# Shared norm-chain semaphores for three RMS norms, and expert dot products taken in two column halves from job 6 on

A Trainium2 kernel in raw Bass, reviewed for correctness before it was run.

## The reference

~~~python
import math
import jax, jax.numpy as jnp
from jax import lax
import numpy as np
D_MODEL = 2048
BATCH = 1
SEQ = 256
DEPTH = 1
SB_HEADS = 8
SB_HEAD_DIM = 128
SB_WIDTH = SB_HEADS * SB_HEAD_DIM
MLA_HEADS = 8
MLA_NOPE_DIM = 128
MLA_ROPE_DIM = 64
MLA_V_DIM = 128
MLA_Q_RANK = 512
MLA_KV_RANK = 256
MLA_WIDTH = MLA_HEADS * MLA_V_DIM
MLA_QK_DIM = MLA_NOPE_DIM + MLA_ROPE_DIM
MIX_WIDTH = SB_WIDTH + MLA_WIDTH
ROPE_THETA = 10000.0
Q_BLOCK = 128
IN_PROJ_WIDTH = 3 * SB_WIDTH + MLA_Q_RANK + MLA_KV_RANK + MLA_ROPE_DIM
IN_SPLITS = [SB_WIDTH, 2 * SB_WIDTH, 3 * SB_WIDTH, 3 * SB_WIDTH + MLA_Q_RANK,
             3 * SB_WIDTH + MLA_Q_RANK + MLA_KV_RANK]
PEER_HEADS = 8
PEER_N_KEYS = 128
PEER_N_EXPERTS = PEER_N_KEYS * PEER_N_KEYS
PEER_QUERY_DIM = 256
PEER_HALF = PEER_QUERY_DIM // 2
PEER_TOPK = 16
PEER_CHUNK = 128
NORM_EPS = 1e-6
kernel_name = "hymba_sba_mla_peer_adaln_block"
def rmsnorm(x, g):
    xf = x.astype(jnp.float32)
    y = xf * lax.rsqrt(jnp.mean(xf * xf, axis=-1, keepdims=True) + NORM_EPS)
    return (y * g.astype(jnp.float32)).astype(x.dtype)
def rope_tables(positions, dtype):
    inv_freq = ROPE_THETA ** (-jnp.arange(0, MLA_ROPE_DIM, 2, dtype=jnp.float32) / MLA_ROPE_DIM)
    ang = positions.astype(jnp.float32)[..., None] * inv_freq
    return jnp.cos(ang).astype(dtype), jnp.sin(ang).astype(dtype)
def apply_rope(x, cos, sin):
    half = x.shape[-1] // 2
    x1, x2 = x[..., :half], x[..., half:]
    return jnp.concatenate([x1 * cos - x2 * sin, x2 * cos + x1 * sin], axis=-1)
def stick_breaking_attention(q, k, v):
    seq = q.shape[1]
    scale = SB_HEAD_DIM ** -0.5
    outs = []
    for blk in range(seq // Q_BLOCK):
        start = blk * Q_BLOCK
        end = start + Q_BLOCK
        z = jnp.einsum('bqhd,bkhd->bhqk', q[:, start:end], k[:, :end]).astype(jnp.float32) * scale
        t_idx = start + jnp.arange(Q_BLOCK)[:, None]
        s_idx = jnp.arange(end)[None, :]
        mask = s_idx < t_idx
        log_one_minus = jnp.where(mask, jax.nn.log_sigmoid(-z), 0.0)
        between = lax.cumsum(log_one_minus, axis=3, reverse=True) - log_one_minus
        weights = jnp.where(mask, jnp.exp(jax.nn.log_sigmoid(z) + between), 0.0)
        outs.append(jnp.einsum('bhqk,bkhd->bqhd', weights.astype(v.dtype), v[:, :end]))
    return jnp.concatenate(outs, axis=1)
def mla_attention(q_nope, q_pe, k_nope, k_pe, v):
    seq = q_nope.shape[1]
    scale = MLA_QK_DIM ** -0.5
    outs = []
    for blk in range(seq // Q_BLOCK):
        start = blk * Q_BLOCK
        end = start + Q_BLOCK
        s = (jnp.einsum('bqhd,bkhd->bhqk', q_nope[:, start:end], k_nope[:, :end])
             + jnp.einsum('bqhr,bkr->bhqk', q_pe[:, start:end], k_pe[:, :end]))
        s = s.astype(jnp.float32) * scale
        t_idx = start + jnp.arange(Q_BLOCK)[:, None]
        s_idx = jnp.arange(end)[None, :]
        s = jnp.where(s_idx <= t_idx, s, -jnp.inf)
        p = jax.nn.softmax(s, axis=-1)
        outs.append(jnp.einsum('bhqk,bkhd->bqhd', p.astype(v.dtype), v[:, :end]))
    return jnp.concatenate(outs, axis=1)
def peer_ffn(h, w_q, keys1, keys2, u_tab, v_tab):
    b, s, d = h.shape
    q = jnp.einsum('bsd,dq->bsq', h, w_q).reshape(b, s, PEER_HEADS, 2, PEER_HALF)
    s1 = jnp.einsum('bshq,hnq->bshn', q[..., 0, :], keys1)
    s2 = jnp.einsum('bshq,hnq->bshn', q[..., 1, :], keys2)
    v1, i1 = lax.top_k(s1, PEER_TOPK)
    v2, i2 = lax.top_k(s2, PEER_TOPK)
    cand = (v1[..., :, None] + v2[..., None, :]).reshape(b, s, PEER_HEADS, PEER_TOPK * PEER_TOPK)
    cand_idx = (i1[..., :, None] * PEER_N_KEYS + i2[..., None, :]).reshape(b, s, PEER_HEADS, PEER_TOPK * PEER_TOPK)
    best, pos = lax.top_k(cand, PEER_TOPK)
    expert_idx = jnp.take_along_axis(cand_idx, pos, axis=-1)
    gates = jax.nn.softmax(best.astype(jnp.float32), axis=-1).astype(h.dtype)
    n_blk = (b * s) // PEER_CHUNK
    hc = h.reshape(n_blk, PEER_CHUNK, d)
    ic = expert_idx.reshape(n_blk, PEER_CHUNK, PEER_HEADS, PEER_TOPK)
    gc = gates.reshape(n_blk, PEER_CHUNK, PEER_HEADS, PEER_TOPK)
    def block_fn(args):
        hx, ix, gx = args
        u = jnp.take(u_tab, ix, axis=0)
        act = jax.nn.gelu(jnp.einsum('chkd,cd->chk', u, hx), approximate=False)
        vv = jnp.take(v_tab, ix, axis=0)
        return jnp.einsum('chk,chkd->cd', gx * act, vv)
    y = lax.map(block_fn, (hc, ic, gc))
    return y.reshape(b, s, d)
def setup_inputs(seed: int = 0) -> dict:
    key = jax.random.key(seed)
    ks = jax.random.split(key, 24)
    f32 = jnp.float32
    D = D_MODEL
    def nrm(k, shape, scale):
        return jax.random.normal(k, shape, f32) * scale
    def gain(k, shape):
        return 1.0 + 0.02 * jax.random.normal(k, shape, f32)
    offset = jax.random.randint(ks[2], (BATCH, 1), 0, 1024, dtype=jnp.int32)
    positions = (offset + jnp.arange(SEQ, dtype=jnp.int32)[None, :]).astype(jnp.int32)
    return {
        "x": nrm(ks[0], (BATCH, SEQ, D), 1.0),
        "c": nrm(ks[1], (BATCH, D), 1.0),
        "positions": positions,
        "w_ada": nrm(ks[3], (DEPTH, D, 6 * D), D ** -0.5),
        "b_ada": nrm(ks[4], (DEPTH, 6 * D), 0.02),
        "norm1_g": gain(ks[5], (DEPTH, D)),
        "w_in": nrm(ks[6], (DEPTH, D, IN_PROJ_WIDTH), D ** -0.5),
        "mla_q_norm_g": gain(ks[7], (DEPTH, MLA_Q_RANK)),
        "w_uq": nrm(ks[8], (DEPTH, MLA_Q_RANK, MLA_HEADS * MLA_QK_DIM), MLA_Q_RANK ** -0.5),
        "mla_kv_norm_g": gain(ks[9], (DEPTH, MLA_KV_RANK)),
        "w_ukv": nrm(ks[10], (DEPTH, MLA_KV_RANK, MLA_HEADS * (MLA_NOPE_DIM + MLA_V_DIM)), MLA_KV_RANK ** -0.5),
        "out_norm_sba_g": gain(ks[11], (DEPTH, SB_WIDTH)),
        "out_norm_mla_g": gain(ks[12], (DEPTH, MLA_WIDTH)),
        "w_o": nrm(ks[13], (DEPTH, MIX_WIDTH, D), MIX_WIDTH ** -0.5),
        "norm2_g": gain(ks[14], (DEPTH, D)),
        "w_peer_q": nrm(ks[15], (DEPTH, D, PEER_HEADS * PEER_QUERY_DIM), D ** -0.5),
        "peer_keys1": nrm(ks[16], (DEPTH, PEER_HEADS, PEER_N_KEYS, PEER_HALF), PEER_HALF ** -0.5),
        "peer_keys2": nrm(ks[17], (DEPTH, PEER_HEADS, PEER_N_KEYS, PEER_HALF), PEER_HALF ** -0.5),
        "peer_u": nrm(ks[18], (DEPTH, PEER_N_EXPERTS, D), D ** -0.5),
        "peer_v": nrm(ks[19], (DEPTH, PEER_N_EXPERTS, D), PEER_HEADS ** -0.5),
        "final_norm_g": gain(ks[20], (D,)),
    }
def reference(x, c, positions, w_ada, b_ada, norm1_g, w_in, mla_q_norm_g, w_uq, mla_kv_norm_g, w_ukv,
              out_norm_sba_g, out_norm_mla_g, w_o, norm2_g, w_peer_q, peer_keys1, peer_keys2,
              peer_u, peer_v, final_norm_g):
    b, s, d = x.shape
    cos, sin = rope_tables(positions, x.dtype)
    c_act = jax.nn.silu(c)
    for l in range(DEPTH):
        mod = (c_act @ w_ada[l] + b_ada[l])[:, None, :]
        sh1, sc1, g1, sh2, sc2, g2 = jnp.split(mod, 6, axis=-1)
        h = rmsnorm(x, norm1_g[l]) * (1.0 + sc1) + sh1
        proj = h @ w_in[l]
        sq, sk, sv, cq, ckv, kr = jnp.split(proj, IN_SPLITS, axis=-1)
        sb_out = stick_breaking_attention(
            sq.reshape(b, s, SB_HEADS, SB_HEAD_DIM),
            sk.reshape(b, s, SB_HEADS, SB_HEAD_DIM),
            sv.reshape(b, s, SB_HEADS, SB_HEAD_DIM)).reshape(b, s, SB_WIDTH)
        q = (rmsnorm(cq, mla_q_norm_g[l]) @ w_uq[l]).reshape(b, s, MLA_HEADS, MLA_QK_DIM)
        q_nope = q[..., :MLA_NOPE_DIM]
        q_pe = apply_rope(q[..., MLA_NOPE_DIM:], cos[:, :, None, :], sin[:, :, None, :])
        kv = (rmsnorm(ckv, mla_kv_norm_g[l]) @ w_ukv[l]).reshape(b, s, MLA_HEADS, MLA_NOPE_DIM + MLA_V_DIM)
        k_nope = kv[..., :MLA_NOPE_DIM]
        v_mla = kv[..., MLA_NOPE_DIM:]
        k_pe = apply_rope(kr, cos, sin)
        mla_out = mla_attention(q_nope, q_pe, k_nope, k_pe, v_mla).reshape(b, s, MLA_WIDTH)
        mixed = jnp.concatenate([rmsnorm(sb_out, out_norm_sba_g[l]),
                                 rmsnorm(mla_out, out_norm_mla_g[l])], axis=-1) @ w_o[l]
        x = x + g1 * mixed
        h2 = rmsnorm(x, norm2_g[l]) * (1.0 + sc2) + sh2
        x = x + g2 * peer_ffn(h2, w_peer_q[l], peer_keys1[l], peer_keys2[l], peer_u[l], peer_v[l])
    return rmsnorm(x, final_norm_g)
_drawn_inputs = setup_inputs
def setup_inputs(seed=0):
    import zlib
    import numpy as np
    out = dict(_drawn_inputs(seed))
    spreads = {}
    factors = {'norm1_g': 3.943,
     'mla_q_norm_g': 8.0,
     'mla_kv_norm_g': 4.349,
     'out_norm_sba_g': 14.246,
     'out_norm_mla_g': 14.623,
     'norm2_g': 10.403,
     'final_norm_g': 8.47}
    for name, (base, spread) in spreads.items():
        noise = np.random.default_rng([zlib.crc32(name.encode()), seed]).standard_normal(out[name].shape)
        drawn = base * np.exp(spread * noise) if base else spread * noise
        out[name] = __import__('jax').numpy.asarray(drawn.astype(out[name].dtype))
    for name, factor in factors.items():
        out[name] = (out[name] * factor).astype(out[name].dtype)
    return out
~~~

## The kernel before

This version passed the check below.

Parts that the change does not touch are left out, as marked.

~~~python
import math
from contextlib import ExitStack
import numpy as np
import concourse.bass as bass
from concourse import mybir
ALU = mybir.AluOpType
ACT = mybir.ActivationFunctionType
AX = mybir.AxisListType
F32 = mybir.dt.float32
F32R = mybir.dt.float32r
I32 = mybir.dt.int32
U32 = mybir.dt.uint32
P = 128
D = 2048
KC = D // P
T = 256
TT = T // P
H = 8
QR, KVR, ROPE, HALF = 512, 256, 64, 32
NK = 128
TOPK = 16
SB_SCALE = 128 ** -0.5
MLA_SCALE = 192 ** -0.5
EPS = 1e-6
NEG = -1e30
NTILES = NK
SLOTS = TT * H * TOPK
QJOBS = TT * H
QUAD = 32
QUADS = P // QUAD
GROUPS = TOPK // QUADS
KB = 1024
HALF_SLOTS = SLOTS // TT
HALF_GROUPS = HALF_SLOTS // QUADS
ALL_GROUPS = SLOTS // QUADS
DENSE = 36
SPARSE = NK - DENSE
PIECE = 4
QUARTER = DENSE // PIECE
BATCH = 8
BATCHES = P // BATCH
def build(nc, x, c, positions, w_ada, b_ada, norm1_g, w_in, mla_q_norm_g, w_uq, mla_kv_norm_g,
# ... lines 43 to 45 left out
    nc_sem = lambda name: ctx.enter_context(nc.semaphore(name))
    BASE = 16512
    A, B, C, E = BASE, BASE + 128 * KB, BASE + 172 * KB, BASE + 196 * KB
# ... lines 49 to 129 left out
    a2c = small("a2c", [P, KC])
    posi = small("posi", [P, TT], I32)
    st = small("st", [P, 16])
    mxd = small("mxd", [P, 2, 8])
    rs_g = small("rs_g", [P, 2 * TT])
    expert = small("expert", [P, TT * H, TOPK], U32)
    gate = small("gate", [P, QJOBS, TOPK])
    gate_sum = small("gate_sum", [P, TT * H])
    hidden = small("hidden", [P, 4, TOPK])
    kept = small("kept", [P, 2, TOPK])
    sparse = small("sparse", [P, TOPK], U32)
    halves = small("halves", [P, TT, 2, H, TOPK])
    iota128 = small("iota128", [P, NK])
    rt = at("rt", e_next[0], [P, 2, H * HALF])
    ident32 = small("ident32", [P, QUAD])
    expert_rows = small("expert_rows", [P, QJOBS, GROUPS, QUADS], U32)
    weight_rows = small("weight_rows", [P, 2, GROUPS, QUADS])
    tk_v = small("tk_v", [P, 3, TOPK])
    tk_i = small("tk_i", [P, 3, TOPK], U32)
# ... lines 149 to 153 left out
    ps = nc.alloc_psum_tensor("ps", [P, 8, 512], F32)
# ... lines 155 to 216 left out
    KH = KC // 2
    EARLY = 2 * KC
    ada_late_loaded = [nc_sem(f"ada_late{b}_loaded") for b in range(3)]
    ada_last_loaded = [nc_sem(f"ada_last{b}_loaded") for b in range(3)]
    LAST_PIECES = 6 * KC - 3
# ... lines 222 to 232 left out
    def ada_sum(k):
# ... lines 234 to 241 left out
        else:
            nc.vector.wait_ge(ada_steps, k - EARLY)
            nc.vector.scalar_tensor_tensor(out=a, in0=piece, scalar=cact[:, kc:kc + 1], in1=a,
                                           op0=ALU.mult, op1=ALU.add).then_inc(ada_steps, 1)
    def ada_sums(lo, hi):
        for k in range(lo, hi):
            ada_sum(k)
# ... lines 249 to 262 left out
    IN_ITEMS = [("cq", 3 * n_in, 512), ("ckv", 3 * n_in + QR, KVR + ROPE),
                ("q0", 0, 512), ("q1", 512, 512), ("k0", n_in, 512), ("k1", n_in + 512, 512),
                ("v0", 2 * n_in, 512), ("v1", 2 * n_in + 512, 512)]
    OPENING = ("cq", "ckv", "q0")
# ... lines 267 to 278 left out
    PAIRS = KC // 2
# ... lines 280 to 308 left out
        plan([f"dw{t}_{b}" for b in range(BATCHES)], [7, 6])
    for n in range(4):
        plan_load(f"w_o{n}", n % 2, halves_read(w_high_read, n, f"w{n}_1_1"))
    for n in range(4):
        plan_load(f"w_pq{n}", n % 2, ((q_half_read, n + 1), unit_read(f"p{2 * n + 1}")))
    x_view = x[0].rearrange("(t p) d -> p t d", p=P)
    VA = [(norm1_g, 0, 16), (norm2_g, 16, 16), (b_ada, 32, 96)]
    VB = [(c, 0, 16), (mla_q_norm_g, 16, 4), (mla_kv_norm_g, 20, 2), (out_norm_sba_g, 22, 8), (out_norm_mla_g, 30, 8), (final_norm_g.unsqueeze(0), 38, 16)]
    inv_freq = (np.float32(10000.0) ** (-np.arange(0, ROPE, 2, dtype=np.float32) / np.float32(ROPE))).astype(np.float32)
    lat_ms, lat_var, lat_std, lat_rstd, lat_normed, kpad_blank, kpad_ready, qpe_ready = map(
        nc_sem, ("lat_ms", "lat_var", "lat_std", "lat_rstd", "lat_normed", "kpad_blank", "kpad_ready", "qpe_ready"))
    h_moved_vec, h_moved_act, h_high, h_low, a1_ready, cact_ready = map(
        nc_sem, ("h_moved_by_vector", "h_moved_by_scalar", "h_high", "h_low", "a1_ready", "cact_ready"))
    wuq_view = w_uq[0].rearrange("(kc p) n -> p kc n", p=P)
    wukv_view = w_ukv[0].rearrange("(kc p) n -> p kc n", p=P)
    wo_view = w_o[0].rearrange("(kc p) n -> p kc n", p=P)
    wpq_view = w_peer_q[0].rearrange("(kc p) n -> p kc n", p=P)
    def group(eng, name, width, kc):
        return loaded(eng, name)[:, 0:kc * width].rearrange("p (kc n) -> p kc n", kc=kc)
    class Pair:
# ... lines 329 to 335 left out
        def chunks(self, columns):
            return columns.rearrange("p (k n) -> p k n", k=2)[:, :, 0:self.width]
        def of(self, part, k, lo=0, n=None):
            return part[:, k, lo:self.width if n is None else lo + n]
        def make_high(self, act, made, read):
# ... lines 341 to 390 left out
    WIDTH = {name: width for name, _, width in IN_ITEMS}
    COL = {name: col for name, col, _ in IN_ITEMS}
    ADA_IN, ADA_OUT = 71, 86
    ada_after = {c: (37 + (c - 4) * 11 // 18, 37 + (c - 3) * 11 // 18) for c in range(4, 22)}
    ada_after.update({c: (48 + (c - 25) * 11 // 15, 48 + (c - 24) * 11 // 15) for c in range(25, 40)})
    JOBS = 2 * H
    neg_abs, log_term, decay_ready, log_weight, weight_exp, weights_ready = map(
        nc_sem, ("neg_abs", "log_term", "decay_ready", "log_weight", "weight_exp", "weights_ready"))
    row_max, row_exp, probs_ready, squares_ready, squares_summed, x2_loaded = map(
        nc_sem, ("row_max", "row_exp", "probs_ready", "squares_ready", "squares_summed", "x2_loaded"))
    SCALED, DECAY, WEIGHT = 0, 1, 2
    PROB, PROBT = 0, 1
    def diagonals(ap):
        return ap.rearrange("p (b n) -> p b n", n=P)[:, 0:3:2, :]
    def steps(k, *stages):
        return [(s, k - lag) for lag, s in stages if 0 <= k - lag < JOBS]
    grp_var, grp_std, grp_rstd, x2_mixed, x2_part, x2_squared, x2_var, x2_std, x2_rstd, xs2_act, xs2_vec = map(
        nc_sem, ("grp_var", "grp_std", "grp_rstd", "x2_mixed", "x2_part", "x2_squared", "x2_var", "x2_std",
                 "x2_rstd", "xs2_act", "xs2_vec"))
    mix_high, mix_low = nc_sem("mix_high"), nc_sem("mix_low")
    a2_ready, keys_loaded = map(nc_sem, ("a2_ready", "keys_loaded"))
    def h2_evict(eng, u):
        bank = full(eng, f"h2T{u}")
        for k in range(2):
            ch = 2 * u + k
            if eng is nc.scalar:
                ins = nc.scalar.activation(h2T[:, ch, :], bank[:, T * k:T * k + T], ACT.Identity,
                                           bias=modc[:, SH2 + ch:SH2 + ch + 1], scale=a2c[:, ch:ch + 1])
            else:
                ins = nc.vector.tensor_scalar(h2T[:, ch, :], bank[:, T * k:T * k + T], a2c[:, ch:ch + 1],
                                              modc[:, SH2 + ch:SH2 + ch + 1], ALU.mult, ALU.add)
        empty(ins, f"h2T{u}")
    u_landed = [nc_sem(f"u_rows{b}_landed") for b in range(len(u_rows))]
    v_landed = [nc_sem(f"v_rows{b}_landed") for b in range(len(v_rows))]
    dense_landed = [nc_sem(f"dense_rows{b}_landed") for b in range(2)]
    first_dense_landed = nc_sem("first_dense_rows_landed")
    tail_landed = [nc_sem(f"tail_rows{k}_landed") for k in range(2)]
    groups_used = nc_sem("v_row_groups_used")
    experts_ready, experts_spread, shifted, exponents, gates_ready, dots, activated, weighted, weights_spread, diagonal, summed, ident32_ready = map(
        nc_sem, ("experts_ready", "experts_spread", "shifted", "exponents", "gates_ready", "dots", "activated", "weighted",
                 "weights_spread", "diagonal", "summed", "ident32_ready"))
    one_hots, row_hots, dense_used, dense_summed, dense_taken, dense_added = map(
        nc_sem, ("one_hots", "row_hots", "dense_used", "dense_summed", "dense_taken", "dense_added"))
    y_taken, y_added, y_squared, y_var, y_std, y_rstd, y_done, out_stored = map(
        nc_sem, ("y_taken", "y_added", "y_squared", "y_var", "y_std", "y_rstd", "y_done", "out_stored"))
    LAST = SLOTS - len(u_rows)
    LEAD, LAG = 31, 20
    HOT_KEY, HOT_END = 99, 160
    LEAD_GROUPS, LAG_GROUPS = (HOT_KEY - LEAD) // QUADS, (HOT_END - LAG) // QUADS
    TAIL = SLOTS - TOPK
    TAIL_FREE = 254
    def group_order(g):
        between = HOT_KEY + (g - LEAD_GROUPS) * (HOT_END - HOT_KEY) // (LAG_GROUPS - LEAD_GROUPS)
        return max(QUADS * g + LAG, min(QUADS * g + LEAD, between))
    def gather_key(n):
        if n < 2:
# ... lines 447 to 506 left out
    with nc.Block() as block:
        @block.sync
        def _(sp):
# ... lines 510 to 568 left out
            for t, lo, hi in ((0, 0, 2), (0, 2, 4), (1, 0, 2), (1, 2, 3), (1, 3, 4)):
                sp.wait_ge(y_done, 4 * t + hi)
                sp.dma_start(out_view[:, t, 512 * lo:512 * hi], x2[:, t, 512 * lo:512 * hi]).then_inc(out_stored, 16)
            sp.wait_ge(out_stored, 80)
        @block.gpsimd
        def _(pool):
# ... lines 575 to 602 left out
            pool.wait_ge(a1_ready, 4)
            nc.gpsimd.memset(kpad[:, :, :, :], 0.0).then_inc(kpad_blank, 1)
            opened_read_through(pool, 2, 2)
            for k in range(EARLY, ADA_IN):
# ... lines 607 to 609 left out
            for k in range(ADA_IN + 3, ADA_OUT + 3):
                ada_load(pool, k)
            pool.wait_ge(x2_squared, 8)
            for k in range(LAST_PIECES, 6 * KC):
                ada_load(pool, k)
# ... lines 615 to 620 left out
            def gather_u(n):
                b = n % len(u_rows)
                if n % TOPK == 0:
                    pool.wait_ge(experts_ready, n // TOPK + 1)
                if n == 0:
                    pool.wait_ge(ada_steps, LAST_PIECES - EARLY)
# ... lines 627 to 656 left out
        def _(pe):
# ... lines 658 to 888 left out
            for u in range(8):
                pe.wait_ge(xs2_act, 1 + u // 4)
                pe.wait_ge(xs2_vec, 1 + u // 4)
                bank = take(pe, f"h2T{u}")
                for k in range(2):
# ... lines 894 to 941 left out
            def row_group(g):
# ... lines 943 to 945 left out
                for n in range(QUADS * g, QUADS * g + QUADS):
                    _, landed, count = v_slot(n)
                    pe.wait_ge(landed, count)
                pe.wait_ge(diagonal, QUADS * (g + 1))
                first, last = g % HALF_GROUPS == 0, g % HALF_GROUPS == HALF_GROUPS - 1
                for k in range(4):
# ... lines 952 to 957 left out
                    if last and k < 3:
                        ins.then_inc(summed, 1)
                ins.then_inc(groups_used, 1)
            def tile_scores(i):
# ... lines 962 to 965 left out
                fill(contract(bank[:, 0:T], lambda k: w[:, k, :], lambda k: h2T[:, k, :], KC), f"S{i}")
            def spread_row(name, columns, lo):
                for g in range(4):
                    bank = take(pe, f"{name}{g}")
# ... lines 970 to 973 left out
            def slots_to_partitions(t):
                pe.wait_ge(gates_ready, H * (t + 1))
                bank = take(pe, f"slots{t}")
                for k in range(2):
# ... lines 978 to 1020 left out
        def _(act):
# ... lines 1022 to 1031 left out
            act.wait_ge(row_var, 2)
            nc.scalar.activation(st[:, 2:4], st[:, 2:4], ACT.Sqrt).then_inc(row_std, 1)
            act.wait_ge(row_rstd, 1)
            for t in range(TT):
                nc.scalar.activation(xs[:, t, :], xs[:, t, :], ACT.Copy, scale=st[:, 2 + t:3 + t]).then_inc(xs_scaled, 1)
            act.wait_ge(trig_arg, 1)
            nc.scalar.activation(trig[:, 5:7, :], trig[:, 2:4, :], ACT.Sin).then_inc(trig_ready, 1)
            for u in range(8):
                bank = full(act, f"xT{u}")
                empty(nc.scalar.copy(hT[:, 2 * u:2 * u + 2, :].rearrange("p k t -> p (k t)"), bank), f"xT{u}")
            def latent(t, name, lo, n):
                empty(nc.scalar.copy(lat[:, t, lo:lo + n], full(act, f"{name}_{t}")[:, 0:n]), f"{name}_{t}")
            def heads_out(name, i):
# ... lines 1045 to 1058 left out
            def latent_squares():
                for t in range(TT):
                    copied(act, f"cq_{t}")
                    copied(act, f"ckv_{t}")
                for t in range(TT):
                    for g, (lo, n) in enumerate(((0, QR), (QR, KVR))):
                        if t + g:
                            act_steps.wait(act)
                        ins = nc.scalar.activation(junk[:, 0:n], lat[:, t, lo:lo + n], ACT.Square,
                                                   accum_out=st[:, 4 + 2 * t + g:5 + 2 * t + g])
                        if t + g < 2:
                            act_steps.add(ins)
                ins.then_inc(lat_ms, 1)
            def latent_std():
                act.wait_ge(lat_var, 1)
                nc.scalar.activation(st[:, 4:8], st[:, 4:8], ACT.Sqrt).then_inc(lat_std, 1)
            def latent_normed():
                act.wait_ge(lat_rstd, 1)
                for t in range(TT):
                    act_steps.add(nc.scalar.activation(lat[:, t, 0:QR], lat[:, t, 0:QR], ACT.Copy, scale=st[:, 4 + 2 * t:5 + 2 * t]))
                    nc.scalar.activation(lat[:, t, QR:QR + KVR], lat[:, t, QR:QR + KVR], ACT.Copy,
                                         scale=st[:, 5 + 2 * t:6 + 2 * t]).then_inc(lat_normed, 1)
            for j in range(4):
                act.wait_ge(a1_ready, j + 1)
                for ch in (4 * j + 2, 4 * j + 3):
                    ins = nc.scalar.activation(hT[:, ch, :], hT[:, ch, :], ACT.Identity,
                                               bias=modc[:, SH1 + ch:SH1 + ch + 1], scale=a1c[:, ch:ch + 1])
# ... lines 1086 to 1160 left out
                empty(nc.scalar.activation(m, b[:, 0:T], ACT.Copy, scale=vcB[:, g:g + 1]), f"o{j}")
            for k in range(JOBS + 6):
                for stage, j in steps(k, (5, head_out), (3, second), (0, scaled_scores), (1, first)):
                    stage(j)
            def gate_rows_out():
                for g in range(4):
                    b = full(act, f"gb{g}")
                    empty(nc.scalar.copy(g1b[:, 512 * g:512 * g + 512], b), f"gb{g}")
            def group_std():
                act.wait_ge(grp_var, 1)
                nc.scalar.activation(rs_g[:, :], rs_g[:, :], ACT.Sqrt).then_inc(grp_std, 1)
            def first_group(n, t):
                b = full(act, f"w{n}_0_{t}")
                if n:
                    act.wait_ge(x2_part, 2 * n - 1 + t)
                empty(nc.scalar.activation(tmpo[:, t, :], b, ACT.Copy, scale=rs_g[:, t:t + 1]), f"w{n}_0_{t}")
            def square(m):
                n, t = m // 2, m % 2
                act.wait_ge(x2_part, m + 1)
                if m:
                    act.wait_ge(x2_squared, m)
                nc.scalar.activation(junk2[:, :], x2[:, t, 512 * n:512 * n + 512], ACT.Square,
                                     accum_out=st[:, 8 + 4 * t + n:9 + 4 * t + n]).then_inc(x2_squared, 1)
            for n in range(4):
                for m in range(PAIRS):
                    if n == 0:
                        copied(act, f"o{4 * m + 2 if 2 * m < H else 4 * m + 3 - 2 * H}")
                        if m == PAIRS - 1:
                            act.wait_ge(squares_summed, JOBS)
                        nc.scalar.copy(mix_high_part[:, 2 * m:2 * m + 2, :], mix[:, 2 * m:2 * m + 2, :]).then_inc(mix_high, 2)
                    Pair(f"w_o{n}", PAIRS * n + m, m, wo_high).make_high(act, w_high, w_high_read)
                    if n == 0 and m == 4:
                        group_std()
                        gate_rows_out()
                    if n and m in (0, 1):
                        if n == 1 and m == 0:
                            act.wait_ge(grp_rstd, 1)
                        first_group(n - 1, m)
                    if n and m in (6, 7):
                        square(2 * n - 2 + m - 6)
                    if n == 3 and m in (5, 6):
                        first_group(3, m - 5)
            for u in range(4):
                b = full(act, f"kT{u}")
                empty(nc.scalar.copy(kT[:, 4 * u:4 * u + 4, :].rearrange("p h n -> p (h n)"), b), f"kT{u}")
            square(6)
            square(7)
            act.wait_ge(x2_var, 1)
            nc.scalar.activation(st[:, 2:4], st[:, 2:4], ACT.Sqrt).then_inc(x2_std, 1)
            act.wait_ge(x2_rstd, 1)
            for c in range(2):
                cols = slice(1024 * c, 1024 * c + 1024)
                nc.scalar.activation(xs2[:, 0, cols], x2[:, 0, cols], ACT.Copy, scale=st[:, 2:3]).then_inc(xs2_act, 1)
            act.wait_ge(a2_ready, 1)
            for u in range(0, 8, 2):
                h2_evict(nc.scalar, u)
            def query(u):
                b = full(act, f"p{u}")
                if u >= 2:
# ... lines 1220 to 1223 left out
                empty(nc.scalar.copy(s_all[:, :, 2 * u:2 * u + 2, :], b.rearrange("p (s t n) -> p t s n", s=2, t=TT)), f"sc{u}")
            def token_rows_out(u):
                t, c = u // 4, u % 4
                empty(nc.scalar.copy(h2[:, t, 512 * c:512 * c + 512], full(act, f"h2_{u}")), f"h2_{u}")
            def exponent(q):
                act.wait_ge(shifted, q + 1)
                g = gate[:, q, :]
                nc.scalar.activation(g, g, ACT.Exp, accum_out=gate_sum[:, q:q + 1]).then_inc(exponents, 1)
            def gelu(q):
                act.wait_ge(dots, TOPK * (q + 1))
                d = hidden[:, q % 4, :]
                nc.scalar.activation(d, d, ACT.Gelu).then_inc(activated, 1)
            def last_gelu(m):
                act.wait_ge(dots, TOPK * (QJOBS - 1) + QUADS * (m + 1))
                d = hidden[:, (QJOBS - 1) % 4, QUADS * m:QUADS * m + QUADS]
                nc.scalar.activation(d, d, ACT.Gelu).then_inc(activated, 1)
            def square(t, c):
                act.wait_ge(y_added, 4 * t + c + 1)
                if c:
                    act.wait_ge(y_squared, 4 * t + c)
                nc.scalar.activation(scaled[t][:, 512 * c:512 * c + 512], x2[:, t, 512 * c:512 * c + 512], ACT.Square,
                                     accum_out=st[:, 8 + 4 * t + c:9 + 4 * t + c]).then_inc(y_squared, 1)
            def std(t):
                act.wait_ge(y_var, t + 1)
                nc.scalar.activation(st[:, 2 + t:3 + t], st[:, 2 + t:3 + t], ACT.Sqrt).then_inc(y_std, 1)
            def spread(dst, src):
                for c in range(QUADS):
# ... lines 1251 to 1253 left out
            def spread_experts(q):
                act.wait_ge(experts_ready, q + 1)
                spread(expert_rows[:, q, :, :], expert[:, q, :]).then_inc(experts_spread, 1)
            for u in range(H):
                if u == 4:
# ... lines 1259 to 1278 left out
            def spread_weights(q):
                act.wait_ge(weighted, q + 1)
                spread(weight_rows[:, q % 2, :, :], kept[:, q % 2, :]).then_inc(weights_spread, 1)
            def last_spread(m):
                q = QJOBS - 1
                act.wait_ge(weighted, q + 1 + m)
                for c in range(QUADS):
                    for i in range(QUADS):
                        ins = nc.scalar.copy(weight_rows[QUAD * i:QUAD * i + QUAD, q % 2, m, c:c + 1],
                                             kept[QUAD * c:QUAD * c + QUAD, q % 2, QUADS * m + i:QUADS * m + i + 1])
                ins.then_inc(weights_spread, 1)
            def diagonals_of(g):
                q, m = divmod(g, GROUPS)
                if g == 0:
                    act.wait_ge(ident32_ready, 1)
                if m == 0 or q == QJOBS - 1:
                    act.wait_ge(weights_spread, q + 1 + (m if q == QJOBS - 1 else 0))
                if g >= GROUPS:
                    group_used(act, g - GROUPS)
                for c in range(QUADS):
                    nc.scalar.activation(diag[(QUADS * g + c) % len(diag)][:, :], ident32[:, :], ACT.Copy,
                                         scale=weight_rows[:, q % 2, m, c:c + 1]).then_inc(diagonal, 1)
            def tile_out(i):
                empty(nc.scalar.activation(weight_tile(tile_of(i)), full(act, f"S{i}")[:, 0:T], ACT.Gelu), f"S{i}")
# ... lines 1303 to 1315 left out
            def slots_out(t):
# ... lines 1317 to 1320 left out
                else:
                    act.wait_ge(experts_ready, QJOBS)
                ins = nc.scalar.copy(slot_rows[:, :, :].rearrange("p k t -> p (k t)"), bank[:, 0:3 * P])
                empty(ins, f"slots{t}")
# ... lines 1325 to 1360 left out
        def _(dve):
# ... lines 1362 to 1376 left out
            dve.wait_ge(row_var, 1)
            nc.vector.tensor_scalar(st[:, 2:4], st[:, 0:2], 1.0 / D, EPS, ALU.mult, ALU.add).then_inc(row_var, 1)
            dve.wait_ge(row_std, 1)
            nc.vector.reciprocal(st[:, 2:4], st[:, 2:4]).then_inc(row_rstd, 1)
            for kc in range(7, 10):
                first_step(0, kc)
# ... lines 1383 to 1389 left out
            MAGIC = 1.5 * 2 ** 23
# ... lines 1391 to 1411 left out
                pair = lambda t: t.rearrange("p (s c) -> p s c", s=2)[:, :, 4 * j:4 * j + 4]
                nc.vector.tensor_tensor(pair(modc[:, 0:2 * KC]), pair(first_bank(j)[:, 0:2 * KC]), pair(vcA[:, 32:32 + 2 * KC]),
                                        ALU.add).then_inc(ada_bias, 1)
                dve.wait_ge(ada_bias, j + 1)
                c = slice(4 * j, 4 * j + 4)
                nc.vector.scalar_tensor_tensor(out=a1c[:, c], in0=modc[:, SC1 + 4 * j:SC1 + 4 * j + 4], scalar=1.0,
                                               in1=vcA[:, c], op0=ALU.add, op1=ALU.mult).then_inc(a1_ready, 1)
                dve.wait_ge(a1_ready, j + 1)
            def latent_var():
                dve.wait_ge(lat_ms, 1)
                lm = st[:, 4:8].rearrange("p (t g) -> p g t", g=2)
                step(nc.vector.tensor_scalar(lm[:, 0, :], lm[:, 0, :], 1.0 / QR, EPS, ALU.mult, ALU.add))
                nc.vector.tensor_scalar(lm[:, 1, :], lm[:, 1, :], 1.0 / KVR, EPS, ALU.mult, ALU.add).then_inc(lat_var, 1)
            def latent_rstd():
                dve.wait_ge(lat_std, 1)
                nc.vector.reciprocal(st[:, 4:8], st[:, 4:8]).then_inc(lat_rstd, 1)
            def rope(x1, x2, o1, o2, cs, sn, r1, r2):
                v.add(nc.vector.tensor_tensor(r1, x1, cs, ALU.mult))
                step(nc.vector.tensor_tensor(r2, x2, sn, ALU.mult))
                step(nc.vector.tensor_tensor(o1, r1, r2, ALU.subtract))
                v.add(nc.vector.tensor_tensor(r1, x2, cs, ALU.mult))
                step(nc.vector.tensor_tensor(r2, x1, sn, ALU.mult))
                return nc.vector.tensor_tensor(o2, r1, r2, ALU.add)
            k0 = QR + KVR
            def latent_rope(t):
                if t == 0:
                    dve.wait_ge(trig_ready, 1)
                    dve.wait_ge(kpad_blank, 1)
                cs, sn = cos[:, HALF * t:HALF * t + HALF], sin[:, HALF * t:HALF * t + HALF]
                step(rope(lat[:, t, k0:k0 + HALF], lat[:, t, k0 + HALF:k0 + ROPE],
# ... lines 1442 to 1468 left out
            for n, (name, _, width) in enumerate(IN_ITEMS[3:]):
                for m in range(PAIRS):
# ... lines 1471 to 1483 left out
                    if c == 16:
                        nc.vector.tensor_copy(kpad[:, 1, :, ROPE:P], kpad[:, 0, :, 0:ROPE]).then_inc(kpad_ready, 1)
                    if c == 24:
                        latent_rstd()
# ... lines 1488 to 1491 left out
            for t in range(TT):
# ... lines 1493 to 1503 left out
                copied(dve, f"qpe{t}")
                nc.vector.tensor_tensor(q[:, :, HALF:ROPE], r1, r2, ALU.add).then_inc(qpe_ready, 1)
                dve.wait_ge(qpe_ready, t + 1)
            ada_finish(3)
            ada_sums(64, ADA_IN)
# ... lines 1509 to 1581 left out
            def second_added(t):
# ... lines 1583 to 1586 left out
                copied(dve, f"w3_1_{t}")
                nc.vector.tensor_tensor(x2[:, t, cols], x2[:, t, cols], tmp, ALU.add).then_inc(x2_part, 1)
            def residual(n, t):
                m, cols = 2 * n + t, slice(512 * n, 512 * n + 512)
# ... lines 1591 to 1596 left out
                if m == 0:
                    dve.wait_ge(x2_loaded, 16)
                    copied(dve, "gb3")
                nc.vector.tensor_tensor(tmp, tmp, g1b[:, cols], ALU.mult).then_inc(x2_mixed, 1)
                dve.wait_ge(x2_mixed, m + 1)
                nc.vector.tensor_tensor(x2[:, t, cols], x2[:, t, cols], tmp, ALU.add).then_inc(x2_part, 1)
            def a2_columns():
                ada_finish(4)
# ... lines 1605 to 1608 left out
            ada_sum(next(ada))
            ada_sum(next(ada))
            for n in range(4):
                for m in range(PAIRS):
                    if n == 0:
                        mixed_low(m)
                    Pair(f"w_o{n}", PAIRS * n + m, m, wo_high).make_low(dve, w_high, w_low)
                    if n == 0 and m == 1:
                        dve.wait_ge(squares_summed, JOBS)
                        nc.vector.tensor_scalar(rs_g[:, :], ps[:, 6, 0:2 * TT], 1.0 / (H * P), EPS, ALU.mult, ALU.add).then_inc(grp_var, 1)
                    if n == 0 and m == 5:
                        dve.wait_ge(grp_std, 1)
                        nc.vector.reciprocal(rs_g[:, :], rs_g[:, :]).then_inc(grp_rstd, 1)
                        dve.wait_ge(grp_rstd, 1)
                    if n and m in (4, 5):
                        residual(n - 1, m - 4)
                    if (n, m) in ((1, 0), (1, 1), (1, 2), (1, 6), (1, 7), (2, 0), (2, 1), (2, 6), (2, 7), (3, 0), (3, 1), (3, 2), (3, 3)):
                        ada_sum(next(ada))
                    if n == 3 and m == 6:
                        a2_columns()
                    if n == 3 and m == 7:
                        first_added(0)
                        first_added(1)
            second_added(0)
            second_added(1)
            dve.wait_ge(x2_squared, 8)
            step(nc.vector.reduce_sum(st[:, 0:2], st[:, 8:16].rearrange("p (t n) -> p t n", n=4), AX.X))
            nc.vector.tensor_scalar(st[:, 2:4], st[:, 0:2], 1.0 / D, EPS, ALU.mult, ALU.add).then_inc(x2_var, 1)
            dve.wait_ge(x2_std, 1)
            nc.vector.reciprocal(st[:, 2:4], st[:, 2:4]).then_inc(x2_rstd, 1)
            dve.wait_ge(x2_rstd, 1)
            for c in range(2):
                cols = slice(1024 * c, 1024 * c + 1024)
                nc.vector.tensor_scalar(xs2[:, 1, cols], x2[:, 1, cols], st[:, 3:4], None, ALU.mult).then_inc(xs2_vec, 1)
            dve.wait_ge(a2_ready, 1)
            for u in range(0, 8, 2):
                h2_evict(nc.vector, u + 1)
            def fence():
                nc.vector.drain()
            def top16(part, values, places, src, again):
# ... lines 1649 to 1664 left out
            def places(q):
                nc.vector.tensor_scalar(tk_ab[:, 0, :], tk_i[:, 2, :], 4, None, ALU.logical_shift_right)
                nc.vector.tensor_scalar(tk_ab[:, 1, :], tk_i[:, 2, :], 15, None, ALU.bitwise_and)
                nc.vector.tensor_scalar(gate[:, q, :], tk_v[:, 2, :], tk_v[:, 2, 0:1], None, ALU.subtract).then_inc(shifted, 1)
                fence()
                nc.vector.tensor_copy(tk_f[:, :, :], tk_ab[:, :, :])
# ... lines 1671 to 1681 left out
            def select(q):
# ... lines 1683 to 1685 left out
                nc.vector.scalar_tensor_tensor(out=expert[:, q, :], in0=halves[:, t, 0, h, :], scalar=float(NK), in1=halves[:, t, 1, h, :],
                                               op0=ALU.mult, op1=ALU.add).then_inc(experts_ready, 1)
            RETRIEVAL = 17
            def retrieve(part, q):
# ... lines 1690 to 1700 left out
                    (places, match, pick, select)[part - 13](*((q,) if part in (13, 16) else ()))
            def dot(n):
                b, use = n % len(u_rows), n // len(u_rows)
                q, k = divmod(n, TOPK)
                dve.wait_ge(u_landed[b], 16 * (use + 1))
                if n == 0:
                    copied(dve, "h2_3")
                if n == HALF_SLOTS:
                    copied(dve, "h2_7")
                nc.vector.scalar_tensor_tensor(out=u_rows[b][:, :], in0=u_rows[b][:, :], scalar=1.0, in1=h2[:, q // H, :], op0=ALU.mult,
                                               op1=ALU.mult, accum_out=hidden[:, q % 4, k:k + 1]).then_inc(dots, 1)
            def gates(q):
                dve.wait_ge(exponents, q + 1)
                step(nc.vector.reciprocal(gate_sum[:, q:q + 1], gate_sum[:, q:q + 1]))
                nc.vector.tensor_scalar(gate[:, q, :], gate[:, q, :], gate_sum[:, q:q + 1], None, ALU.mult).then_inc(gates_ready, 1)
            def weights(q):
                d, k = hidden[:, q % 4, :], kept[:, q % 2, :]
                if q >= 2:
                    dve.wait_ge(weights_spread, q - 1)
                v.add(nc.vector.memset(k, 0.0))
                v.add(nc.vector.tensor_scalar(sparse[:, :], halves[:, q // H, 0, q % H, :], float(SPARSE), None, ALU.is_lt))
                dve.wait_ge(gates_ready, q + 1)
                dve.wait_ge(activated, q + 1)
                step(nc.vector.tensor_tensor(d, d, gate[:, q, :], ALU.mult))
                nc.vector.copy_predicated(k, sparse[:, :], d).then_inc(weighted, 1)
            def last_weights(m):
                q, some = QJOBS - 1, slice(QUADS * m, QUADS * m + QUADS)
                d, k = hidden[:, q % 4, some], kept[:, q % 2, some]
                if m == 0:
                    dve.wait_ge(weights_spread, q - 1)
                    dve.wait_ge(weighted, q)
                    v.add(nc.vector.memset(kept[:, q % 2, :], 0.0))
                    v.add(nc.vector.tensor_scalar(sparse[:, :], halves[:, q // H, 0, q % H, :], float(SPARSE), None, ALU.is_lt))
                    dve.wait_ge(gates_ready, q + 1)
                dve.wait_ge(activated, q + 1 + m)
                step(nc.vector.tensor_tensor(d, d, gate[:, q, some], ALU.mult))
                nc.vector.copy_predicated(k, sparse[:, some], d).then_inc(weighted, 1)
            def one_hot(i):
                t, b = divmod(i, BATCHES)
# ... lines 1740 to 1759 left out
            def quarter_added(c):
                cols = slice(512 * c, 512 * c + 512)
                for t in range(TT):
# ... lines 1763 to 1767 left out
                    if c:
                        dve.wait_ge(dense_added, TT * c)
                    nc.vector.tensor_tensor(dense_sums[:, t, :], ps[:, 4 + t, :], g2b[:, cols], ALU.mult).then_inc(dense_taken, 1)
                dve.wait_ge(dense_taken, TT * (c + 1))
                dve.wait_ge(y_added, 4)
                for t in range(TT):
                    nc.vector.tensor_tensor(x2[:, t, cols], x2[:, t, cols], dense_sums[:, t, :], ALU.add).then_inc(dense_added, 1)
            def take_sums(t, c):
                cols = slice(512 * c, 512 * c + 512)
                if c < 3:
                    dve.wait_ge(summed, 3 * t + c + 1)
                else:
                    group_used(dve, HALF_GROUPS * (t + 1) - 1)
                if t == c == 0:
                    copied(dve, "g2b3")
                nc.vector.tensor_tensor(scaled[t][:, cols], ps[:, c, :], g2b[:, cols], ALU.mult).then_inc(y_taken, 1)
            def residual(t, c):
                cols = slice(512 * c, 512 * c + 512)
# ... lines 1786 to 1789 left out
            def variance(t):
                dve.wait_ge(y_squared, 4 * t + 4)
                step(nc.vector.reduce_sum(st[:, t:t + 1], st[:, 8 + 4 * t:12 + 4 * t], AX.X))
                nc.vector.tensor_scalar(st[:, 2 + t:3 + t], st[:, t:t + 1], 1.0 / D, EPS, ALU.mult, ALU.add).then_inc(y_var, 1)
            def normed(t):
                dve.wait_ge(y_std, t + 1)
                nc.vector.reciprocal(st[:, 4 + t:5 + t], st[:, 2 + t:3 + t]).then_inc(y_rstd, 1)
                dve.wait_ge(y_rstd, t + 1)
                for c in range(4):
# ... lines 1799 to 1836 left out
            dve.wait_ge(const_ready, 1)
            nc.vector.reduce_sum(ident32[:, :], ident[:, :].rearrange("p (c j) -> p j c", j=QUAD), AX.X).then_inc(ident32_ready, 1)
            for part in range(RETRIEVAL):
                retrieve(part, 0)
# ... lines 1841 to 1853 left out
_INS = ["x", "c", "positions", "w_ada", "b_ada", "norm1_g", "w_in", "mla_q_norm_g", "w_uq", "mla_kv_norm_g", "w_ukv",
        "out_norm_sba_g", "out_norm_mla_g", "w_o", "norm2_g", "w_peer_q", "peer_keys1", "peer_keys2", "peer_u",
        "peer_v", "final_norm_g"]
def kernel(**inputs):
# ... lines 1858 to 1861 left out
    for name in _INS:
        a = np.ascontiguousarray(inputs[name])
        arrays[f"in_{name}"] = a
        args.append(nc.dram_tensor(f"in_{name}", a.shape, mybir.dt.from_np(a.dtype), kind="ExternalInput").ap())
    u = inputs["peer_u"][0][P * SPARSE:].reshape(DENSE, P, KC, P).transpose(0, 3, 2, 1)
    w = inputs["peer_v"][0][P * SPARSE:].reshape(QUARTER, PIECE, P, 4, 512).transpose(3, 0, 2, 1, 4)
    for name, a in (("dense_u", u), ("dense_v", w)):
        a = np.ascontiguousarray(a).reshape(DENSE, P, D)
        arrays[f"in_{name}"] = a
        args.append(nc.dram_tensor(f"in_{name}", a.shape, mybir.dt.from_np(a.dtype), kind="ExternalInput").ap())
    args.append(nc.dram_tensor("out_0", (1, T, D), F32, kind="ExternalOutput").ap())
# ... lines 1873 to 1876 left out
~~~

## The change

The mean-square, variance, square-root and reciprocal steps of the latent, group and second-residual norms alternate between ScalarE and VectorE. Each chain now counts its steps on one semaphore instead of three or four, which frees semaphores. From query job 6 on, each expert dot product runs as two 1024-column VectorE instructions. The first half accumulates into a new `hidden_half`, the second into `hidden`, and one add per job (one per quad in the last job) joins them before Gelu through the new semaphore `halves_joined`.

~~~diff
--- before.py
+++ after.py
@@ -135,8 +135,9 @@
     expert = small("expert", [P, TT * H, TOPK], U32)
     gate = small("gate", [P, QJOBS, TOPK])
     gate_sum = small("gate_sum", [P, TT * H])
     hidden = small("hidden", [P, 4, TOPK])
+    hidden_half = small("hidden_half", [P, 4, TOPK])
     kept = small("kept", [P, 2, TOPK])
     sparse = small("sparse", [P, TOPK], U32)
     halves = small("halves", [P, TT, 2, H, TOPK])
     iota128 = small("iota128", [P, NK])
@@ -314,10 +315,10 @@
     x_view = x[0].rearrange("(t p) d -> p t d", p=P)
     VA = [(norm1_g, 0, 16), (norm2_g, 16, 16), (b_ada, 32, 96)]
     VB = [(c, 0, 16), (mla_q_norm_g, 16, 4), (mla_kv_norm_g, 20, 2), (out_norm_sba_g, 22, 8), (out_norm_mla_g, 30, 8), (final_norm_g.unsqueeze(0), 38, 16)]
     inv_freq = (np.float32(10000.0) ** (-np.arange(0, ROPE, 2, dtype=np.float32) / np.float32(ROPE))).astype(np.float32)
-    lat_ms, lat_var, lat_std, lat_rstd, lat_normed, kpad_blank, kpad_ready, qpe_ready = map(
-        nc_sem, ("lat_ms", "lat_var", "lat_std", "lat_rstd", "lat_normed", "kpad_blank", "kpad_ready", "qpe_ready"))
+    lat_norm, lat_normed, kpad_blank, kpad_ready, qpe_ready = map(
+        nc_sem, ("lat_norm", "lat_normed", "kpad_blank", "kpad_ready", "qpe_ready"))
     h_moved_vec, h_moved_act, h_high, h_low, a1_ready, cact_ready = map(
         nc_sem, ("h_moved_by_vector", "h_moved_by_scalar", "h_high", "h_low", "a1_ready", "cact_ready"))
     wuq_view = w_uq[0].rearrange("(kc p) n -> p kc n", p=P)
     wukv_view = w_ukv[0].rearrange("(kc p) n -> p kc n", p=P)
@@ -403,11 +404,10 @@
     def diagonals(ap):
         return ap.rearrange("p (b n) -> p b n", n=P)[:, 0:3:2, :]
     def steps(k, *stages):
         return [(s, k - lag) for lag, s in stages if 0 <= k - lag < JOBS]
-    grp_var, grp_std, grp_rstd, x2_mixed, x2_part, x2_squared, x2_var, x2_std, x2_rstd, xs2_act, xs2_vec = map(
-        nc_sem, ("grp_var", "grp_std", "grp_rstd", "x2_mixed", "x2_part", "x2_squared", "x2_var", "x2_std",
-                 "x2_rstd", "xs2_act", "xs2_vec"))
+    grp_norm, x2_mixed, x2_part, x2_squared, x2_norm, xs2_act, xs2_vec = map(
+        nc_sem, ("grp_norm", "x2_mixed", "x2_part", "x2_squared", "x2_norm", "xs2_act", "xs2_vec"))
     mix_high, mix_low = nc_sem("mix_high"), nc_sem("mix_low")
     a2_ready, keys_loaded = map(nc_sem, ("a2_ready", "keys_loaded"))
     def h2_evict(eng, u):
         bank = full(eng, f"h2T{u}")
@@ -425,16 +425,17 @@
     dense_landed = [nc_sem(f"dense_rows{b}_landed") for b in range(2)]
     first_dense_landed = nc_sem("first_dense_rows_landed")
     tail_landed = [nc_sem(f"tail_rows{k}_landed") for k in range(2)]
     groups_used = nc_sem("v_row_groups_used")
-    experts_ready, experts_spread, shifted, exponents, gates_ready, dots, activated, weighted, weights_spread, diagonal, summed, ident32_ready = map(
+    experts_ready, experts_spread, shifted, exponents, gates_ready, dots, activated, weighted, weights_spread, diagonal, summed, ident32_ready, halves_joined = map(
         nc_sem, ("experts_ready", "experts_spread", "shifted", "exponents", "gates_ready", "dots", "activated", "weighted",
-                 "weights_spread", "diagonal", "summed", "ident32_ready"))
+                 "weights_spread", "diagonal", "summed", "ident32_ready", "halves_joined"))
     one_hots, row_hots, dense_used, dense_summed, dense_taken, dense_added = map(
         nc_sem, ("one_hots", "row_hots", "dense_used", "dense_summed", "dense_taken", "dense_added"))
     y_taken, y_added, y_squared, y_var, y_std, y_rstd, y_done, out_stored = map(
         nc_sem, ("y_taken", "y_added", "y_squared", "y_var", "y_std", "y_rstd", "y_done", "out_stored"))
     LAST = SLOTS - len(u_rows)
+    HALVED = 6
     LEAD, LAG = 31, 20
     HOT_KEY, HOT_END = 99, 160
     LEAD_GROUPS, LAG_GROUPS = (HOT_KEY - LEAD) // QUADS, (HOT_END - LAG) // QUADS
     TAIL = SLOTS - TOPK
@@ -1067,14 +1068,14 @@
                         ins = nc.scalar.activation(junk[:, 0:n], lat[:, t, lo:lo + n], ACT.Square,
                                                    accum_out=st[:, 4 + 2 * t + g:5 + 2 * t + g])
                         if t + g < 2:
                             act_steps.add(ins)
-                ins.then_inc(lat_ms, 1)
+                ins.then_inc(lat_norm, 1)
             def latent_std():
-                act.wait_ge(lat_var, 1)
-                nc.scalar.activation(st[:, 4:8], st[:, 4:8], ACT.Sqrt).then_inc(lat_std, 1)
+                act.wait_ge(lat_norm, 2)
+                nc.scalar.activation(st[:, 4:8], st[:, 4:8], ACT.Sqrt).then_inc(lat_norm, 1)
             def latent_normed():
-                act.wait_ge(lat_rstd, 1)
+                act.wait_ge(lat_norm, 4)
                 for t in range(TT):
                     act_steps.add(nc.scalar.activation(lat[:, t, 0:QR], lat[:, t, 0:QR], ACT.Copy, scale=st[:, 4 + 2 * t:5 + 2 * t]))
                     nc.scalar.activation(lat[:, t, QR:QR + KVR], lat[:, t, QR:QR + KVR], ACT.Copy,
                                          scale=st[:, 5 + 2 * t:6 + 2 * t]).then_inc(lat_normed, 1)
@@ -1166,10 +1167,10 @@
                 for g in range(4):
                     b = full(act, f"gb{g}")
                     empty(nc.scalar.copy(g1b[:, 512 * g:512 * g + 512], b), f"gb{g}")
             def group_std():
-                act.wait_ge(grp_var, 1)
-                nc.scalar.activation(rs_g[:, :], rs_g[:, :], ACT.Sqrt).then_inc(grp_std, 1)
+                act.wait_ge(grp_norm, 1)
+                nc.scalar.activation(rs_g[:, :], rs_g[:, :], ACT.Sqrt).then_inc(grp_norm, 1)
             def first_group(n, t):
                 b = full(act, f"w{n}_0_{t}")
                 if n:
                     act.wait_ge(x2_part, 2 * n - 1 + t)
@@ -1193,9 +1194,9 @@
                         group_std()
                         gate_rows_out()
                     if n and m in (0, 1):
                         if n == 1 and m == 0:
-                            act.wait_ge(grp_rstd, 1)
+                            act.wait_ge(grp_norm, 3)
                         first_group(n - 1, m)
                     if n and m in (6, 7):
                         square(2 * n - 2 + m - 6)
                     if n == 3 and m in (5, 6):
@@ -1204,11 +1205,11 @@
                 b = full(act, f"kT{u}")
                 empty(nc.scalar.copy(kT[:, 4 * u:4 * u + 4, :].rearrange("p h n -> p (h n)"), b), f"kT{u}")
             square(6)
             square(7)
-            act.wait_ge(x2_var, 1)
-            nc.scalar.activation(st[:, 2:4], st[:, 2:4], ACT.Sqrt).then_inc(x2_std, 1)
-            act.wait_ge(x2_rstd, 1)
+            act.wait_ge(x2_norm, 1)
+            nc.scalar.activation(st[:, 2:4], st[:, 2:4], ACT.Sqrt).then_inc(x2_norm, 1)
+            act.wait_ge(x2_norm, 3)
             for c in range(2):
                 cols = slice(1024 * c, 1024 * c + 1024)
                 nc.scalar.activation(xs2[:, 0, cols], x2[:, 0, cols], ACT.Copy, scale=st[:, 2:3]).then_inc(xs2_act, 1)
             act.wait_ge(a2_ready, 1)
@@ -1229,13 +1230,16 @@
                 act.wait_ge(shifted, q + 1)
                 g = gate[:, q, :]
                 nc.scalar.activation(g, g, ACT.Exp, accum_out=gate_sum[:, q:q + 1]).then_inc(exponents, 1)
             def gelu(q):
-                act.wait_ge(dots, TOPK * (q + 1))
+                if q < HALVED:
+                    act.wait_ge(dots, TOPK * (q + 1))
+                else:
+                    act.wait_ge(halves_joined, q + 1 - HALVED)
                 d = hidden[:, q % 4, :]
                 nc.scalar.activation(d, d, ACT.Gelu).then_inc(activated, 1)
             def last_gelu(m):
-                act.wait_ge(dots, TOPK * (QJOBS - 1) + QUADS * (m + 1))
+                act.wait_ge(halves_joined, QJOBS - HALVED + m)
                 d = hidden[:, (QJOBS - 1) % 4, QUADS * m:QUADS * m + QUADS]
                 nc.scalar.activation(d, d, ACT.Gelu).then_inc(activated, 1)
             def square(t, c):
                 act.wait_ge(y_added, 4 * t + c + 1)
@@ -1417,15 +1421,15 @@
                 nc.vector.scalar_tensor_tensor(out=a1c[:, c], in0=modc[:, SC1 + 4 * j:SC1 + 4 * j + 4], scalar=1.0,
                                                in1=vcA[:, c], op0=ALU.add, op1=ALU.mult).then_inc(a1_ready, 1)
                 dve.wait_ge(a1_ready, j + 1)
             def latent_var():
-                dve.wait_ge(lat_ms, 1)
+                dve.wait_ge(lat_norm, 1)
                 lm = st[:, 4:8].rearrange("p (t g) -> p g t", g=2)
                 step(nc.vector.tensor_scalar(lm[:, 0, :], lm[:, 0, :], 1.0 / QR, EPS, ALU.mult, ALU.add))
-                nc.vector.tensor_scalar(lm[:, 1, :], lm[:, 1, :], 1.0 / KVR, EPS, ALU.mult, ALU.add).then_inc(lat_var, 1)
+                nc.vector.tensor_scalar(lm[:, 1, :], lm[:, 1, :], 1.0 / KVR, EPS, ALU.mult, ALU.add).then_inc(lat_norm, 1)
             def latent_rstd():
-                dve.wait_ge(lat_std, 1)
-                nc.vector.reciprocal(st[:, 4:8], st[:, 4:8]).then_inc(lat_rstd, 1)
+                dve.wait_ge(lat_norm, 3)
+                nc.vector.reciprocal(st[:, 4:8], st[:, 4:8]).then_inc(lat_norm, 1)
             def rope(x1, x2, o1, o2, cs, sn, r1, r2):
                 v.add(nc.vector.tensor_tensor(r1, x1, cs, ALU.mult))
                 step(nc.vector.tensor_tensor(r2, x2, sn, ALU.mult))
                 step(nc.vector.tensor_tensor(o1, r1, r2, ALU.subtract))
@@ -1614,13 +1618,13 @@
                         mixed_low(m)
                     Pair(f"w_o{n}", PAIRS * n + m, m, wo_high).make_low(dve, w_high, w_low)
                     if n == 0 and m == 1:
                         dve.wait_ge(squares_summed, JOBS)
-                        nc.vector.tensor_scalar(rs_g[:, :], ps[:, 6, 0:2 * TT], 1.0 / (H * P), EPS, ALU.mult, ALU.add).then_inc(grp_var, 1)
+                        nc.vector.tensor_scalar(rs_g[:, :], ps[:, 6, 0:2 * TT], 1.0 / (H * P), EPS, ALU.mult, ALU.add).then_inc(grp_norm, 1)
                     if n == 0 and m == 5:
-                        dve.wait_ge(grp_std, 1)
-                        nc.vector.reciprocal(rs_g[:, :], rs_g[:, :]).then_inc(grp_rstd, 1)
-                        dve.wait_ge(grp_rstd, 1)
+                        dve.wait_ge(grp_norm, 2)
+                        nc.vector.reciprocal(rs_g[:, :], rs_g[:, :]).then_inc(grp_norm, 1)
+                        dve.wait_ge(grp_norm, 3)
                     if n and m in (4, 5):
                         residual(n - 1, m - 4)
                     if (n, m) in ((1, 0), (1, 1), (1, 2), (1, 6), (1, 7), (2, 0), (2, 1), (2, 6), (2, 7), (3, 0), (3, 1), (3, 2), (3, 3)):
                         ada_sum(next(ada))
@@ -1632,12 +1636,12 @@
             second_added(0)
             second_added(1)
             dve.wait_ge(x2_squared, 8)
             step(nc.vector.reduce_sum(st[:, 0:2], st[:, 8:16].rearrange("p (t n) -> p t n", n=4), AX.X))
-            nc.vector.tensor_scalar(st[:, 2:4], st[:, 0:2], 1.0 / D, EPS, ALU.mult, ALU.add).then_inc(x2_var, 1)
-            dve.wait_ge(x2_std, 1)
-            nc.vector.reciprocal(st[:, 2:4], st[:, 2:4]).then_inc(x2_rstd, 1)
-            dve.wait_ge(x2_rstd, 1)
+            nc.vector.tensor_scalar(st[:, 2:4], st[:, 0:2], 1.0 / D, EPS, ALU.mult, ALU.add).then_inc(x2_norm, 1)
+            dve.wait_ge(x2_norm, 2)
+            nc.vector.reciprocal(st[:, 2:4], st[:, 2:4]).then_inc(x2_norm, 1)
+            dve.wait_ge(x2_norm, 3)
             for c in range(2):
                 cols = slice(1024 * c, 1024 * c + 1024)
                 nc.vector.tensor_scalar(xs2[:, 1, cols], x2[:, 1, cols], st[:, 3:4], None, ALU.mult).then_inc(xs2_vec, 1)
             dve.wait_ge(a2_ready, 1)
@@ -1706,10 +1710,22 @@
                 if n == 0:
                     copied(dve, "h2_3")
                 if n == HALF_SLOTS:
                     copied(dve, "h2_7")
-                nc.vector.scalar_tensor_tensor(out=u_rows[b][:, :], in0=u_rows[b][:, :], scalar=1.0, in1=h2[:, q // H, :], op0=ALU.mult,
-                                               op1=ALU.mult, accum_out=hidden[:, q % 4, k:k + 1]).then_inc(dots, 1)
+                if q < HALVED:
+                    parts = [(0, D, hidden)]
+                else:
+                    parts = [(0, D // 2, hidden_half), (D // 2, D, hidden)]
+                for lo, hi, total in parts:
+                    ins = nc.vector.scalar_tensor_tensor(out=u_rows[b][:, lo:hi], in0=u_rows[b][:, lo:hi], scalar=1.0,
+                                                         in1=h2[:, q // H, lo:hi], op0=ALU.mult,
+                                                         op1=ALU.mult, accum_out=total[:, q % 4, k:k + 1])
+                ins.then_inc(dots, 1)
+                some = QUADS if q == QJOBS - 1 else TOPK
+                if q >= HALVED and k % some == some - 1:
+                    dve.wait_ge(dots, n + 1)
+                    d, e = (a[:, q % 4, k + 1 - some:k + 1] for a in (hidden, hidden_half))
+                    nc.vector.tensor_tensor(d, d, e, ALU.add).then_inc(halves_joined, 1)
             def gates(q):
                 dve.wait_ge(exponents, q + 1)
                 step(nc.vector.reciprocal(gate_sum[:, q:q + 1], gate_sum[:, q:q + 1]))
                 nc.vector.tensor_scalar(gate[:, q, :], gate[:, q, :], gate_sum[:, q:q + 1], None, ALU.mult).then_inc(gates_ready, 1)
~~~

## The check

The check is the build for the chip, then a run in the instruction-level simulator with its race detector on. The run must end, and the outputs must be finite and agree with the reference within bounds. The ways it can end:

A. it passes
B. a data race: two accesses to the same memory (SBUF, PSUM or DRAM) that nothing orders, a PSUM bank conflict among them
C. a semaphore race: a wait that different increments can meet, or an increment or clear that is not ordered with a wait and can change what the wait sees
D. deadlock or hang: instructions wait on each other for ever, whether the build finds the cycle, the simulator stops, or the run times out
E. NaN or inf turns up in an output or on the way
F. wrong values: finite, but they differ from the reference by more than the check allows
G. a read of memory that was never written or still holds another tile's data, or an access out of bounds
H. the build refuses the kernel: no space, an operand or instruction that the hardware rules do not allow, or a check of the builder such as low-precision accumulation
I. the chip stops the program with an error

## The review, before the run

**Merged semaphores.** Two engines now increment each of these, so every wait value must have only one way to be met.
- `lat_norm`: ScalarE squares bring it to 1. VectorE waits 1 and `latent_var` makes 2. ScalarE waits 2 and Sqrt makes 3. VectorE waits 3 and the reciprocal makes 4. `latent_normed` waits 4. Each increment follows a wait on the previous one, so no two are concurrent.
- `latent_var` has two instructions, but only the second increments `lat_norm`; the first goes through `step`.
- `grp_norm`: VectorE 1, ScalarE 2, VectorE 3. VectorE itself and `first_group` both wait 3. `group_std` runs once, at n=0, m=4.
- `x2_norm`: the same 1, 2, 3 pattern, with both engines waiting 3 before scaling.
- Name lists unpack correctly: 5, 7 and 13 names against 5, 7 and 13 strings. Every visible use of the removed names is rewritten. Net semaphore use falls by six.

**`dots`.** The loop over `parts` keeps the last `ins`, so there is still one increment per slot and `dots` is n+1 after slot n. Gathers that reuse `u_rows[b]` keep their counts. The first half has no increment and relies on in-order completion within VectorE. The passing kernel already depends on this: `h2_evict` issues two `tensor_scalar` and attaches `empty` to the second only. `last_spread` does the same on ScalarE with 16 copies and one increment.

**Join, read after write.** The PSUM-free add reads accumulator outputs just written on the same engine. `dve.wait_ge(dots, n + 1)` covers the second half of slot n and everything before it. It waits only on an instruction already issued, so it cannot block for ever.

**Join counts.**
- Jobs 6 to 14 join at k=15, once each: 9 increments. `gelu(q)` waits `q + 1 - HALVED`, which is 1 for q=6 and 9 for q=14.
- Job 15 uses `some = QUADS = 4` and joins at k=3, 7, 11 and 15, giving 10 to 13. `last_gelu(m)` waits `QJOBS - HALVED + m` = 10+m. These match.
- Slices `k + 1 - some:k + 1` are 0:16, or 0:4, 4:8, 8:12 and 12:16 for job 15. These are exactly the slices `last_gelu` reads.
- `activated` still ends at 15+4, as `last_weights` expects.

**Buffer reuse.** `hidden_half[:, q % 4]` is written and read only by VectorE, and returns four jobs later. `weights(q)` waits `activated`, which follows `halves_joined`, and the existing `hidden` ring already needs that before job q+4. In job 15, later dots write columns disjoint from the quad under Gelu.

**Uninitialised reads.** Each joined slice of `hidden_half` has all its columns written in the same job. `accum_out` overwrites, as the unreset `hidden` ring already assumed.

**Shapes and in-place use.** The halves 0:1024 and 1024:2048 are disjoint in `u_rows`, and `h2` takes the same slices. The join has out equal to in0 elementwise. All operands start at partition 0, so no quadrant mismatch arises.

**Numerics.** Two fp32 partial sums and one add differ from the single sum only by rounding. Expert selection does not depend on these dots.

**Least trust: space.** `small("hidden_half", ...)` adds 4·16·4 = 256 bytes per partition in a packed region. E starts at 16512 + 196·1024 = 217216, leaving 12160 bytes below 229376. The overlay of `rt` at `e_next[0]` suggests that room is tight. `hidden_half` precedes `rt`, so `rt` and the `small` buffers after it shift together and their overlay is unchanged. The total is in lines not shown, so overflow cannot be excluded; nothing visible indicates it. A stale semaphore name in a hidden line would likewise stop the build.

Chances: A 86%, B 3%, C 3%, D 1%, E 0.5%, F 1.5%, G 1%, H 3.5%, I 0.5%.
Forecast: A

## The result

The version passed the check. It also gave the right result on a Trainium2 chip.

## Why

The change rests on two things: shared counters with one way to reach each value, and a join with one increment per Gelu wait.

**Shared norm semaphores.** `lat_norm` is raised in a strict relay.
- The last square on ScalarE makes 1.
- `dve.wait_ge(lat_norm, 1)` lets `latent_var` make 2.
- `act.wait_ge(lat_norm, 2)` lets Sqrt make 3.
- `dve.wait_ge(lat_norm, 3)` lets the reciprocal make 4, which `latent_normed` waits for.

No two increments can be in flight together, so each value names one event. `grp_norm` and `x2_norm` run VectorE, ScalarE, VectorE in the same way, with 3 as the final value. Had the first `tensor_scalar` of `latent_var` raised `lat_norm` instead of going through `step`, the count would have come to 2 with the KVR columns still unscaled, and the Sqrt could have started on them (not run).

**One increment per slot.** `ins.then_inc(dots, 1)` stands after the `parts` loop, so only the second half raises `dots`, and it stands at n + 1 after slot n. Moved inside the loop, it would count two per slot from job 6. `dve.wait_ge(dots, n + 1)` could then be met too early (not run).

**The join reads fresh accumulator outputs.** It is issued on the engine that wrote them. The Trainium skill (VectorE: DVE Perf Modes) says that VectorE's pipeline flush does not make a read after write on the same engine safe, and that a semaphore does. The wait on `dots` is that semaphore. The first half has no increment of its own; it is older than the second half on the same engine, and ScalarE and VectorE queues are strict FIFO. The race detector accepted this order.

**Gelu waits for the join, not for the dots.** `gelu` takes `halves_joined` at `q + 1 - HALVED`. Jobs 6 to 14 give 1 to 9. Job 15 joins at k = 3, 7, 11 and 15, giving 10 to 13, and `last_gelu(m)` waits for `QJOBS - HALVED + m`, which is 10 to 13. Had Gelu kept its wait on `dots`, it could have started before the add, on the second half alone and with nothing ordering the two (not run). Had job 15 joined once, at k = 15, the count could not have passed 10, and the 11 that `last_gelu(1)` waits for would never have come (not run).

**Columns match.** `k + 1 - some:k + 1` gives 0:16 in jobs 6 to 14 and the four quads in job 15, the same slices Gelu reads. Every column of `hidden_half` that is joined was written in the same job, so its blank start is never read.

**Reuse of the ring.** `hidden_half[:, q % 4]` returns after four jobs and only VectorE touches it. `weights(q)` waits for `activated`, which follows the join of job q.

**Space.** The tile adds 16 × 4 × 4 = 256 bytes per partition. The build accepted it, so there was room.

The evidence does not settle how much room is left, whether the split is faster, or why it starts at job 6. No run with a wait left out is shown.

## On a chip

A simulator pass leaves open whether VectorE's accumulator outputs have really landed when the join reads them; the skill page on VectorE reports reads of a value the same engine has just written coming back stale on trn2 without a semaphore, and here the code waits on `dots`. The reported Trainium2 run gave the right result, but it says nothing of timings that did not occur in it.

## The review in hindsight

The review was right. The deciding step was the join count: "9 increments" for jobs 6 to 14, then 10 to 13 for job 15 against "`QJOBS - HALVED + m` = 10+m". Together with "there is still one increment per slot", it closes both the early Gelu and the wait that is never met.

The relay argument for the merged semaphores was also sound: for `lat_norm` it checked each increment against the wait before it and not only the totals, and for `grp_norm` and `x2_norm` it gave the order more briefly.

One argument rests on the version before. For the unsignalled first half, the review cites `h2_evict` and `last_spread` as precedents. In those, one increment on the last of several instructions stands for them all; the join leans on the same order within VectorE, through the wait on `dots`, which the review names in its next paragraph. The place of least trust, space, turned out to be harmless, and the review rightly did not forecast from it.

## What to carry to other kernels

When several semaphores are folded into one, check that each increment is ordered after the one before it, as it is here by a wait on the value before it, so that every count stands for one event. When one ScalarE or VectorE instruction is split in two on the same engine, check that the increment sits on the last part, and that each reader of the result waits for the step that completes it. This does not carry over to DMAs, which do not complete in the order of issue. Count the increments by job, special last job included, against every wait value. Check that a VectorE read of a value VectorE has just accumulated is explicitly ordered after the write, as the semaphore wait on `dots` does here.
